# A change to a kernel

A Trainium2 kernel in raw Bass. Each change is traced through the code before it is run; then its result is given, and at the end why.

## The inputs

From the reference program:

~~~python
D_MODEL = 1024
BATCH = 1
SEQ = 512
DEPTH = 1
HEAD_DIM = 64
N_DIFF_HEADS = 4
DIFF_V_DIM = 2 * HEAD_DIM
N_SB_HEADS = 8
DIFF_QK_WIDTH = N_DIFF_HEADS * 2 * HEAD_DIM
DIFF_V_WIDTH = N_DIFF_HEADS * DIFF_V_DIM
SB_WIDTH = N_SB_HEADS * HEAD_DIM
MIX_WIDTH = DIFF_V_WIDTH + SB_WIDTH
QKV_WIDTH = 2 * DIFF_QK_WIDTH + DIFF_V_WIDTH + 3 * SB_WIDTH
QKV_SPLITS = (DIFF_QK_WIDTH, 2 * DIFF_QK_WIDTH, 2 * DIFF_QK_WIDTH + DIFF_V_WIDTH,
              2 * DIFF_QK_WIDTH + DIFF_V_WIDTH + SB_WIDTH,
              2 * DIFF_QK_WIDTH + DIFF_V_WIDTH + 2 * SB_WIDTH)
D_FF = 2816
CONV_WIDTH = 3
N_BUCKETS = 32
MAX_DISTANCE = 128
Q_BLOCK = 128
RMS_EPS = 1e-6
MIX_WIDTH_2 = D_MODEL
NSA_HEADS = MIX_WIDTH_2 // 2 // HEAD_DIM
NSA_KV_HEADS = 2
SWA_HEADS = MIX_WIDTH_2 // 2 // HEAD_DIM
SWA_KV_HEADS = 2
CMP_BLOCK = 32
CMP_STRIDE = 16
CMP_HIDDEN = 256
SEL_BLOCK = 64
SEL_TOPK = 16
SEL_Q_CHUNK = 64
NSA_WINDOW = 512
SWA_WINDOW = 128
BAND_BLOCK = 128
N_NSA_BRANCHES = 3
def setup_inputs(seed=0):
    out = dict(first_inputs(seed))
    for name, value in second_inputs(seed + 1).items():
        if name != "x":
            out[name + "_2"] = value
    return out
def setup_inputs(seed=0):
    import zlib
    import numpy as np
    out = dict(_drawn_inputs(seed))
    spreads = {}
    factors = {'lambda_q1': 3.721,
     'lambda_k1': 2.7,
     'lambda_q2': 64.0,
     'conv_b': 6.533,
     'cmp_k_pos_2': 27.021,
     'cmp_k_b1_2': 64.0,
     'cmp_v_b1_2': 21.551,
     'swa_sinks_2': 6.992}
    for name, (base, spread) in spreads.items():
        noise = np.random.default_rng([zlib.crc32(name.encode()), seed]).standard_normal(out[name].shape)
        drawn = base * np.exp(spread * noise) if base else spread * noise
        out[name] = jnp.asarray(drawn.astype(out[name].dtype))
    for name, factor in factors.items():
        out[name] = (out[name] * factor).astype(out[name].dtype)
    return out
~~~

## The kernel

This version passes the check below. Parts that the changes do not touch are left out, as marked.

~~~python
from contextlib import ExitStack
import math
import numpy as np
import concourse.bass as bass
from concourse import mybir
F32 = mybir.dt.float32
F32R = mybir.dt.float32r
I32 = mybir.dt.int32
ALU = mybir.AluOpType
ACT = mybir.ActivationFunctionType
AX_X = mybir.AxisListType.X
P = 128
T = 512
TB = T // P
D = 1024
KC = D // P
HD = 64
# ... lines 18 to 20 left out
RING = 6
AHEAD = RING - 1
DEEP = 4
# ... lines 24 to 30 left out
CMP_BLOCK, CMP_STRIDE, CMP_HID = 32, 16, 256
NCMP = (T - CMP_BLOCK) // CMP_STRIDE + 1
# ... lines 33 to 77 left out
    order += [U_MIX + (17 + CMP_AT[name] if name in CMP_AT else MIX_AT[name]) for name in FILL2_TASKS]
    return order + [U_WO2 + j for j in WO_ORDER] + list(range(U_UP3, N_UNITS))
MIX_AT = {n: i for i, n in enumerate(("q0", "q1", "q2", "q3", "ks", "kw", "kc", "vc",
                                      "qb0", "qb1", "qb2", "qb3", "kb"))}
CMP_AT = {f"{n}{t}": 4 * s + t for s, n in enumerate(("cmp_k", "cmp_v")) for t in range(4)}
MIX_FIRST = ["ks", "kw", "q0", "q1"]
FILL2_TASKS = (["kc", "vc", "q2"] + [f"cmp_k{t}" for t in range(4)] + ["q3"]
               + [f"cmp_v{t}" for t in range(4)] + ["kb", "qb0", "qb1", "qb2", "qb3"])
ORDER = unit_order()
def fill2_unit(name):
    return U_FILL2 + FILL2_TASKS.index(name)
def chunk_unit(ci):
    return (4 if ci < 4 else 8) + ci
CHUNK_BANK = [4, 5, 7, 6] + [7 - ci % 2 for ci in range(4, 16)]
EVAC2 = [n for n in MIX_FIRST + FILL2_TASKS if n in MIX_AT]
BANK2 = {"ks": 0, "kw": 1, "q0": 2, "q1": 3, "vc": 7}
NAT_BANK = [4, 5, 7, 2]
TURN_ORDER = [[c if kind == "diff" else 4 + c for kind, c in GROUPS1], [0, 1, 2, 3, 4, 6, 5, 7]]
FILL2 = [4] * 48 + [6] * 4 + [0] + [6] * 4 + [0] + [3] * 8 + [0] + [3] * 8 + [0] + [3] * 8
FILL2 = FILL2 + [(0, 4), 0] + [(0, 4), (3, 0)] * 5 + [(3, 12), (12, 6), 6]
def fill2_steps(name):
    return sum(12 if n in CMP_AT else 24 for n in FILL2_TASKS[:FILL2_TASKS.index(name) + 1])
def filled(table, count):
    total = 0
    for n, f in enumerate(table):
        total += sum(f) if isinstance(f, tuple) else f
        if total >= count:
            return n
    raise AssertionError(count)
FILL1 = ([7] * 8 + [8] * 4) * 2 + [7] * 8 + [6] * 4 + [5] * 4 + [4] * 3
FILL1 = FILL1 + [(0, 4)] * 2 + [(3, 4)] * 4 + [(3, 12), (12, 6)]
def turn_steps(g):
    return 4 * (g + 1) + 3 * max(0, g - 1)
NEXT_LATE = {14: 46, 15: 49}
def bucket_runs():
    exact = N_BUCKETS // 2
    runs = [(b, b, b) for b in range(exact)]
    d = np.arange(exact, T)
    large = exact + (np.log(d.astype(np.float32) / exact) / math.log(MAX_DISTANCE / exact)
                     * (N_BUCKETS - exact)).astype(np.int32)
    large = np.minimum(large, N_BUCKETS - 1)
    for b in range(exact, N_BUCKETS):
        at = d[large == b]
        if len(at):
            runs.append((b, int(at[0]), int(at[-1])))
    return runs
def build(nc, weights, x_t, params, rows, table_t, bias_line, out_t):
    with ExitStack() as top:
        def sem(name):
            return top.enter_context(nc.semaphore(name))
        def sb(name, shape, dtype=F32, ctx=top):
            return ctx.enter_context(nc.sbuf_tensor(name, shape, dtype))
        row = sb("row", [P, N_ROW])
        epsc = sb("epsc", [P, 1])
        rcol = sb("rcol", [P, TB])
        sb("gap0", [P, 8])
        w_hi = sb("w_hi", [P, RING, UNIT], F32R)
        with ExitStack() as scope:
            stage = sb("stage", [P, RING, UNIT], ctx=scope)
# ... lines 137 to 143 stand in the diff
        tab = sb("tab", [N_DIFF, N_BUCKETS])
        gates = sb("gates", [P, TB, 3 * N_NSA])
        sb("gap1", [P, 8])
        sq = sb("sq", [P, 2, T])
        rstd = sb("rstd", [P, T])
        tmp = sb("tmp", [P, 2, T])
        with ExitStack() as scope:
            Y2 = sb("Y2", [P, KC, T], ctx=scope)
        H_hi = sb("H_hi", [P, KC, T], F32R)
        H_lo = sb("H_lo", [P, KC, T], F32R)
        with ExitStack() as scope:
            A = sb("A", [P, FC, T], ctx=scope)
            A_hi = sb("A_hi", [P, DEEP, T], F32R, scope)
            A_lo = sb("A_lo", [P, DEEP, T], F32R, scope)
            conv = sb("conv", [P, 2, 2, T], ctx=scope)
        with ExitStack() as scope:
            with ExitStack() as inner:
                kp_hi_flat = sb("kp_hi", [P, 2 * T], F32R, inner)
                kp_lo_flat = sb("kp_lo", [P, 2 * T], F32R, inner)
            L1 = sb("L1", [P, 2, T], ctx=scope)
            scratch = sb("scratch", [P, 2 * T], ctx=scope)
            with ExitStack() as inner:
                C = sb("C", [P, 8, T], ctx=inner)
            with ExitStack() as inner:
                K_f = sb("K_f", [P, 2, T], ctx=inner)
                QF = sb("QF", [P, 6, T], ctx=inner)
                B_f = sb("B_f", [P, T], ctx=inner)
                QB = sb("QB", [P, 4, T], ctx=inner)
            with ExitStack() as inner:
                T_hi = sb("T_hi", [P, KC, T], F32R, inner)
            QK = sb("QK", [P, 16, T], ctx=scope)
            V = sb("V", [P, 2, TB, T], ctx=scope)
            O = sb("O", [P, TB, D], ctx=scope)
            with ExitStack() as inner:
                T_lo = sb("T_lo", [P, KC, T], F32R, inner)
            strip = sb("strip", [P, 8, T], ctx=scope)
            L0 = sb("L0", [P, 2, T], ctx=scope)
            ident_r = sb("ident_r", [P, P], F32R, scope)
            mask_r = sb("mask_r", [P, P], F32R, scope)
            cdist = sb("cdist", [P, P], ctx=scope)
            kc2 = sb("kc2", [P, 64], ctx=scope)
            hid = sb("hid", [P, 2, 2, 2 * NCMP], ctx=scope)
        W, WT = sq, tmp
        line = O[0:N_DIFF, 0, 0:LINE]
        kpair = V[:, 1, 0:2, :]
        def as_windows(t):
            return t[:, 0:16 * 2 * NCMP].rearrange("p (j n) -> p j n", j=16)
        kp_hi, kp_lo = as_windows(kp_hi_flat), as_windows(kp_lo_flat)
        kp = as_windows(scratch)
        def LM(m, n):
            return (L0, L1)[m][:, n % 2, :]
        def hidden(s):
            return QF[0:2 * NCMP, 0, s * CMP_HID:(s + 1) * CMP_HID]
        HOME2 = {"ks": K_f[:, 0, :], "kw": K_f[:, 1, :], "kb": B_f[:, :], "kc": QF[:, 0, :], "vc": QF[:, 1, :]}
        for r in range(4):
            HOME2[f"q{r}"], HOME2[f"qb{r}"] = QF[:, 2 + r, :], QB[:, r, :]
        vc4 = QF[:, 0, :]
        def cmp_L(g):
            return L1[:, g, :]
        def cmp_PT(h):
            return scratch[:, bass.ts(h, P)]
        def swa_strip(h):
            home = V[:, 1, h // 2, :]
            return home[:, (h % 2) * 256:(h % 2 + 1) * 256]
        PS = top.enter_context(nc.psum_tensor("PS", [P, 8, T], F32))
        def pc(name, k, n=1):
            a, _ = PARAMS[name]
            return par[:, a + k:a + k + n]
        loaded = [sem(f"loaded{i}") for i in range(RING)]
        hi_done = sem("hi_done")
        lo_done = sem("lo_done")
        unit_done = sem("unit_done")
        x_loaded = [sem(f"x_loaded{i}") for i in range(4)]
        x0_loaded, w0_loaded, w0_hi, w0_lo, gain_loaded = map(sem, ("x0_loaded", "w0_loaded", "w0_hi", "w0_lo", "gain_loaded"))
        par_loaded, row_loaded, tab_loaded = map(sem, ("par_loaded", "row_loaded", "tab_loaded"))
        const_done = sem("const_done")
        dve_self = sem("dve_self")
        act_self = sem("act_self")
        line_out = sem("line_out")
        out_done = sem("out_done")
        block = top.enter_context(nc.Block())
        y_done = [sem(f"y_done{i}") for i in range(3)]
        unit_end = {}
        _ended = 0
        for _u in range(N_UNITS):
            _last = [(U_DN1, 0), (U_DN2, 1), (U_DN3, 2)]
            _of = [i for d, i in _last if d + FC - 2 <= _u < d + FC]
            if _of:
                unit_end[_u] = (y_done[_of[0]], KC)
            else:
                _ended += 1
                unit_end[_u] = (unit_done, _ended)
        def wait_unit(eng, u):
            done, count = unit_end[u]
            eng.wait_ge(done, count)
        norm_summed = sem("norm_summed")
        norm_log = sem("norm_log")
        norm_inverse = sem("norm_inverse")
        STAT = 6
        norms = []
        class Norm:
            def __init__(self, name, at, kind, src, before=None, stay=(), order=range(KC)):
                self.name, self.at, self.src, self.before, self.stay, self.order = name, at, src, before, stay, order
                self.total = rstd[:, :] if before is None else conv[:, 0, 0, :]
                if before is None and at > 1:
                    self.ready = sem(f"{name}_ready")
                self.fold = kind == "fold"
                self.adds = KC - 1 if self.fold else KC - 3 if kind == "final" else KC - 2
                self.banks = (2, 4) if kind == "final" else (STAT, 2)
                self.passed = 1 if self.fold else 2
                for other in norms:
                    self.passed += other.passes
# ... lines 256 to 261 stand in the diff
                    self.done = sem(f"{name}_done")
                else:
                    self.scaled = sem(f"{name}_scaled")
                if kind == "post":
                    self.x_done = sem(f"{name}_x_done")
            def wait_ready(self, eng, k):
                if self.at == 1:
                    eng.wait_ge(x_loaded[k // 2] if k else x0_loaded, 16)
                elif self.before is None:
                    eng.wait_ge(self.ready, k + 1)
                else:
                    eng.wait_ge(self.before.x_done, k + 1)
            def place(self, k):
                return PS[:, k, :] if k in self.stay else self.src[:, k, :]
        n_attn_pre = Norm("attn_pre", 1, "fold", X)
        n_attn_post = Norm("attn_post", 2, "post", QK, stay=(KC - 1,))
        n_ffn_pre = Norm("ffn_pre", 3, "fold", X, n_attn_post)
        n_ffn_post = Norm("ffn_post", 4, "post", Y2, stay=[k for k in range(KC) if k not in MOVED])
        n_ffn1 = Norm("ffn1", 5, "fold", X, n_ffn_post)
        n_mix = Norm("mix", 6, "fold", X)
        n_ffn2 = Norm("ffn2", 7, "fold", X, order=WO_ORDER)
        n_final = Norm("final", 8, "final", X)
        def halves():
            return [slice(0, T // 2), slice(T // 2, T)]
        def act_square(act, n, k, src):
            if k >= 2:
                act.wait_ge(n.added, max(1, k - 2))
            if n.fold or k < KC - 1:
                act.activation(sq[:, k % 2, :], src, ACT.Square).then_inc(n.squared, 1)
            else:
                for cols in halves():
                    act.activation(sq[:, k % 2, cols], src[:, cols], ACT.Square).then_inc(n.squared, 1)
        def dve_add(dve, n, k):
            dve.wait_ge(n.squared, k + 1)
            if k >= 2:
# ... lines 297 to 321 stand in the diff
                act.activation(rstd[:, cols], PS[:, n.banks[half], cols], ACT.Ln, bias=epsc[:, 0:1]).then_inc(norm_log, 1)
                act.wait_ge(norm_log, count)
                act.activation(rstd[:, cols], rstd[:, cols], ACT.Exp, scale=-0.5).then_inc(norm_inverse, 1)
        def act_fold(act, n, k):
            n.wait_ready(act, k)
            c = n.order[k]
            act.activation(H_hi[:, c, :], X[:, c, :], ACT.Copy, scale=pc(n.name, c)).then_inc(n.hi, 1)
        def act_norm(act, n):
            for k in range(KC):
                act_square(act, n, k, X[:, k, :])
            act_inverse(act, n)
        def dve_fold(dve, n, k):
            dve.wait_ge(n.hi, k + 1)
            c = n.order[k]
            dve.scalar_tensor_tensor(out=H_lo[:, c, :], in0=X[:, c, :], scalar=pc(n.name, c),
                                     in1=H_hi[:, c, :].bitcast(F32), op0=ALU.mult,
                                     op1=ALU.subtract).then_inc(n.done, 1)
# ... lines 339 to 344 stand in the diff
            for part in ([range(units - late), range(units - late, units)] if late else [range(units)]):
                pe.wait_ge(lo_done, u0 + part[-1] + 1)
                for k in range(KC):
                    pe.wait_ge(n.hi, k + 1)
                    c = n.order[k]
                    for j in part:
                        for w in (w_hi, w_lo):
                            pe.matmul(PS[:, j, :], w[:, (u0 + j) % RING, bass.ts(c, P)], H_hi[:, c, :],
                                      start=(k == 0 and w is w_hi), stop=False)
            for j in range(units):
                for k in range(KC):
                    if j == 0:
                        pe.wait_ge(n.done, k + 1)
                    c = n.order[k]
                    m = pe.matmul(PS[:, j, :], w_hi[:, (u0 + j) % RING, bass.ts(c, P)], H_lo[:, c, :],
                                  start=False, stop=(k == KC - 1))
                m.then_inc(unit_done, 1)
        def dve_post(dve, n):
            for half, cols in enumerate(halves()):
                dve.wait_ge(norm_inverse, n.passed - 1 + half)
                dve.scalar_tensor_tensor(out=tmp[:, 0, cols], in0=n.place(0)[:, cols], scalar=pc(n.name, 0),
                                         in1=rstd[:, cols], op0=ALU.mult, op1=ALU.mult).then_inc(n.scaled, 1)
                dve.wait_ge(n.scaled, half + 1)
                add = dve.tensor_tensor(X[:, 0, cols], X[:, 0, cols], tmp[:, 0, cols], ALU.add)
            add.then_inc(n.x_done, 1)
            for k in range(1, KC):
                if k >= 2:
                    dve.wait_ge(n.x_done, k - 1)
                dve.scalar_tensor_tensor(out=tmp[:, k % 2, :], in0=n.place(k), scalar=pc(n.name, k),
                                         in1=rstd[:, :], op0=ALU.mult, op1=ALU.mult).then_inc(n.scaled, 1)
                dve.wait_ge(n.scaled, k + 2)
                dve.tensor_tensor(X[:, k, :], X[:, k, :], tmp[:, k % 2, :], ALU.add).then_inc(n.x_done, 1)
        def split_matmul(pe, out, w_slot, w_cols, h_hi, h_lo, first, last, skip=False):
            a, b = w_hi[:, w_slot, w_cols], w_lo[:, w_slot, w_cols]
            pe.matmul(out, a, h_hi, start=first, stop=False, skip_group_check=skip)
            pe.matmul(out, a, h_lo, start=False, stop=False, skip_group_check=skip)
            return pe.matmul(out, b, h_hi, start=False, stop=last, skip_group_check=skip)
        def pe_chunk(pe, slot, bank, hi=H_hi, lo=H_lo):
            for k in range(KC):
                m = split_matmul(pe, PS[:, bank, :], slot, bass.ts(k, P), hi[:, k, :], lo[:, k, :],
                                 k == 0, k == KC - 1)
            m.then_inc(unit_done, 1)
        def pe_token_unit(pe, u, t, banks, width, free=None):
            for tb in range(TB):
                for kk in range(2):
                    k = 2 * t + kk
                    wh = w_hi[:, u % RING, kk * T:kk * T + width]
                    wl = w_lo[:, u % RING, kk * T:kk * T + width]
                    hh, hl = H_hi[:, k, bass.ts(tb, P)], H_lo[:, k, bass.ts(tb, P)]
                    o = PS[:, banks[tb], 0:width]
                    if free and kk == 0 and tb in free:
                        pe.wait_ge(*free[tb])
                    pe.matmul(o, hh, wh, start=(k == 0), stop=False)
                    pe.matmul(o, hh, wl, start=False, stop=False)
                    m = pe.matmul(o, hl, wh, start=False, stop=(k == KC - 1))
            m.then_inc(unit_done, 1)
        def act_hi(act, u):
            if u < N_UNITS:
                slot = u % RING
                act.wait_ge(loaded[slot], 16 * (u // RING + 1))
                act.activation(w_hi[:, slot, :], stage[:, slot, :], ACT.Copy).then_inc(hi_done, 1)
        def act_next(act, u):
            act_hi(act, u + AHEAD)
        def pool_lo(pool, u):
            slot = u % RING
            pool.wait_ge(hi_done, u + 1)
            for half in range(2):
                cols = bass.ts(half, T)
                lo = pool.tensor_tensor(w_lo[:, slot, cols], stage[:, slot, cols], w_hi[:, slot, cols].bitcast(F32),
                                        ALU.subtract)
# ... lines 415 to 425 left out
        def pe_ffn(pe, inst, u_up, u_dn, norm):
# ... lines 427 to 434 left out
            for f in range(FC - 2):
# ... lines 436 to 438 left out
                for at, m in enumerate(FIRST_ORDER if f == 0 else range(KC)):
                    if f == 0 and at in (2, 4, 6):
                        pe.wait_ge(zs, z0 + 2 * FC - 6 + at)
                    mm = split_matmul(pe, PS[:, m, :], slot, bass.ts(m, P), A_hi[:, f % DEEP, :], A_lo[:, f % DEEP, :],
                                      f == 0, False)
                mm.then_inc(unit_done, 1)
            pe.wait_ge(lo_done, u_dn + FC)
            for m in LAST_ORDER[inst]:
                for f in (FC - 2, FC - 1):
                    if m == LAST_ORDER[inst][0]:
                        pe.wait_ge(a_lo_done, inst * FC + f + 1)
                    mm = split_matmul(pe, PS[:, m, :], (u_dn + f) % RING, bass.ts(m, P), A_hi[:, f % DEEP, :],
                                      A_lo[:, f % DEEP, :], False, f == FC - 1)
                mm.then_inc(y_done[inst], 1)
        def act_ffn(act, inst, u_up, u_dn, convolved):
            g0 = inst * FC
            def split(f):
# ... lines 456 to 458 left out
                act.activation(A_hi[:, f % DEEP, :], A[:, f, :], ACT.Copy).then_inc(a_hi_done, 1)
# ... lines 460 to 492 left out
        def dve_strip(dve, h):
            dve.wait_ge(const_done, 16)
            dve.tensor_scalar(strip[:, h, :], L0[:, 1, :], slope(h), None, ALU.mult).then_inc(strips_done[1], 1)
        def dve_ffn(dve, inst, u_up, u_dn, convolved):
# ... lines 497 to 503 left out
            def split(f):
                dve.wait_ge(a_hi_done, g0 + f + 1)
                dve.tensor_tensor(A_lo[:, f % DEEP, :], A[:, f, :], A_hi[:, f % DEEP, :].bitcast(F32),
                                  ALU.subtract).then_inc(a_lo_done, 1)
# ... lines 508 to 605 left out
        for items in (items1, items2):
            pre, at = 0, 0
            for n, it in enumerate(items):
# ... lines 609 to 611 left out
                it.bank = [(it.map0 + m) % 3 for m in range(len(it.maps))]
# ... lines 613 to 632 left out
        T_PS, PV_PS = 3, 5
# ... lines 634 to 670 left out
        def pe_attn(pe, a, fill=None, per_item=()):
# ... lines 672 to 675 left out
            for n in range(len(items) + 3):
# ... lines 677 to 683 left out
                if it is not None and (it.kind == "diff" or n % 2 == 0):
# ... lines 685 to 688 left out
                    for cols in pieces(it.nk):
                        last = cols.stop == it.nk
                        for x, m in maps:
                            q, k = x.maps[m]
                            mm = pe.matmul(PS[:, x.bank[m], cols], q, k[:, cols], start=True,
                                           stop=(not last or x.kind != "sb"))
                            if last and (x.kind == "soft" or m == 1):
                                mm.then_inc(a.qk_done, 1)
                    if it.kind == "sb":
                        for x, m in maps:
                            pe.matmul(PS[:, x.bank[0], x.nk - P:x.nk], ident_r[:, :], mask_r[:, :],
                                      start=False, stop=True).then_inc(a.qk_done, 1)
                run_fill(early)
                if 2 <= n < len(items) + 2:
# ... lines 703 to 706 left out
                    for kb in range(it.nk // P):
                        mm = pe.transpose(PS[:, T_PS + it.n % 2, bass.ts(kb, P)], W[:, it.n % 2, bass.ts(kb, P)], ident[:, :])
                    mm.then_inc(a.turned, 1)
                run_fill(late)
                if n >= 3:
# ... lines 712 to 715 left out
                    for kb in range(it.nk // P):
                        mm = pe.matmul(PS[:, PV_PS, 0:it.dv], WT[:, it.n % 2, bass.ts(kb, P)], it.v[kb],
                                       start=(kb == 0), stop=(kb == it.nk // P - 1))
                    mm.then_inc(a.pv_done, 1)
                for what in a.hooks["pe"].get(n, []):
                    what(pe)
        def act_attn(act, a, link, after):
            items = a.items
            for n in range(len(items) + 2):
                for what in a.hooks["act0"].get(n, []):
                    what(act)
                if n < len(items) and items[n].kind == "sb":
# ... lines 728 to 734 left out
                    c = link(act.activation(z, PS[:, it.bank[0], 0:it.nk], ACT.Abs))
# ... lines 736 to 757 left out
                if n >= 2:
# ... lines 759 to 762 left out
                    act.activation(WT[:, it.n % 2, 0:it.nk], PS[:, T_PS + it.n % 2, 0:it.nk], ACT.Copy).then_inc(a.wt_ready, 1)
                for what in a.hooks["act"].get(n, []):
                    what(act)
        def dve_attn(dve, a, link, after):
            items = a.items
            for n in range(len(items) + 4):
# ... lines 769 to 782 left out
                if n < len(items):
# ... lines 784 to 790 left out
                    S = PS[:, it.bank[0], 0:it.nk]
                    if it.kind == "sb":
# ... lines 793 to 798 left out
                        dve.tensor_tensor(z, S, z, ALU.subtract).then_inc(a.s_read, 1)
                    else:
                        for m in range(len(it.maps)):
                            dve.tensor_tensor_reduce(
                                out=LM(m, n)[:, 0:it.nk], in0=PS[:, it.bank[m], 0:it.nk], in1=it.bias,
# ... lines 804 to 836 left out
        def pe_turn1(pe, b, g):
            k, bank = TURN_ORDER[b][g], 7
# ... lines 839 to 848 left out
            for i in range(TB):
                mm = pe.transpose(PS[:, bank, bass.ts(i, P)], O[:, i, bass.ts(k, P)], ident[:, :])
                if i == TB - 1:
                    mm.then_inc(o_turned[b], 1)
# ... lines 853 to 856 left out
        def act_turn1(act, b, g):
            act.wait_ge(o_turned[b], g + 1)
            act.activation(turned(b, g)[0], PS[:, 7, :], ACT.Copy).then_inc(o_hi[b], 1)
        def dve_turn1(dve, b, g):
            hi, lo = turned(b, g)
            dve.wait_ge(o_hi[b], g + 1)
            dve.tensor_tensor(lo, PS[:, 7, :], hi.bitcast(F32), ALU.subtract).then_inc(o_split[b], 1)
        def pe_wo1(pe, b, at, groups):
            u, j = (U_WO, U_WO2)[b] + at, WO_ORDER[at]
            for g in groups:
                hi, lo = turned(b, g)
                pe.wait_ge(o_split[b], g + 1)
                cols = bass.ts(TURN_ORDER[b][g], P)
                for x, (w, h) in enumerate(((w_hi, hi), (w_hi, lo), (w_lo, hi))):
                    mm = pe.matmul(PS[:, j, :], w[:, u % RING, cols], h, start=(g == 0 and x == 0),
                                   stop=(g == 7 and x == 2))
                    if g == 7 and x == 2:
                        mm.then_inc(unit_done, 1)
                    yield
        def pe_chunk_steps(pe, u, bank):
            pe.wait_ge(lo_done, u + 1)
            for k in range(KC):
                for x, (w, h) in enumerate(((w_hi, H_hi), (w_hi, H_lo), (w_lo, H_hi))):
                    mm = pe.matmul(PS[:, bank, :], w[:, u % RING, bass.ts(k, P)], h[:, k, :],
                                   start=(k == 0 and x == 0), stop=(k == KC - 1 and x == 2))
                    if k == KC - 1 and x == 2:
                        mm.then_inc(unit_done, 1)
# ... lines 884 to 902 left out
        def pe_mlp(pe, name):
# ... lines 904 to 913 left out
            for j4 in range(4):
                j, cols = 4 * t + j4, slice(j4 * CMP_HID, (j4 + 1) * CMP_HID)
                pe.matmul(o, kp_hi[:, j, :], w_hi[:, u % RING, cols], start=(j == 0), stop=False)
                yield
                pe.matmul(o, kp_hi[:, j, :], w_lo[:, u % RING, cols], start=False, stop=False)
                yield
                mm = pe.matmul(o, kp_lo[:, j, :], w_hi[:, u % RING, cols], start=False, stop=(j == 15))
                if j4 == 3:
                    mm.then_inc(unit_done, 1)
# ... lines 923 to 961 left out
        def head_group(p):
            heads = 1 if GROUPS1[p][0] == "diff" else 2
            k = TURN_ORDER[0][p]
            cols = O[:, :, bass.ts(k, P)]
            done = groups1[p + 1] if p < 7 else len(items1)
            return cols, heads, done
        def pool_head_square(p):
            def what(pool):
                cols, _, done = head_group(p)
                pool.wait_ge(at1.o_done, done)
                z = scratch[:, 0:T].rearrange("p (i d) -> p i d", i=TB)
                pool.tensor_tensor(z, cols, cols, ALU.mult).then_inc(head_sq, 1)
            return what
        def pool_head_scale(p):
            def what(pool):
                cols, heads, _ = head_group(p)
                pool.wait_ge(head_root, p + 1)
                if heads == 1:
                    x = cols
# ... lines 981 to 987 left out
                else:
                    x = cols.rearrange("p i (h d) -> p i h d", h=2)
# ... lines 990 to 1031 left out
        def pe_rcol(pe, n):
            pe.wait_ge(norm_inverse, n.passed)
            for tb in range(TB):
                mm = pe.transpose(PS[:, STAT, bass.ts(tb, P)], rstd[:, bass.ts(tb, P)], ident[:, :])
            mm.then_inc(rcol_turned, 1)
        def dve_rcol(dve, b):
            dve.wait_ge(rcol_turned, b + 1)
            dve.tensor_copy(rcol[:, :], PS[:, STAT, :].rearrange("p (b c) -> p b c", b=TB)[:, :, 0]).then_inc(rcol_done, 1)
# ... lines 1040 to 1059 left out
        def act_windows(s):
            def what(act):
                act.wait_ge(cm["kp"], s + 1)
                act.activation(kp_hi, kp, ACT.Copy).then_inc(cm["kp_hi"], 1)
            return what
        def pool_windows_lo(s):
            def what(pool):
                pool.wait_ge(cm["kp_hi"], s + 1)
                pool.tensor_tensor(kp_lo, kp, kp_hi.bitcast(F32), ALU.subtract).then_inc(cm["kp_lo"], 1)
            return what
        def act_hidden(s):
            def what(act):
                act.wait_ge(cm["raw"], 64)
                wait_unit(act, fill2_unit(("cmp_k3", "cmp_v3")[s]))
                act.activation(hidden(s), PS[0:2 * NCMP, 7, 0:CMP_HID], ACT.Copy).then_inc(cm["mlp"], 1)
            return what
        def pe_hidden(pe):
            pe.wait_ge(cm["mlp"], 2)
            for s in range(2):
                for half in range(2):
                    at = s * CMP_HID + half * P
                    mm = pe.transpose(PS[:, 7, at:at + 2 * NCMP], hidden(s)[:, bass.ts(half, P)],
                                      ident[0:2 * NCMP, 0:2 * NCMP])
            mm.then_inc(cm["pre_t"], 1)
# ... lines 1084 to 1091 left out
        def pe_second(pe):
# ... lines 1093 to 1097 left out
            for i in range(4):
                for g in range(2):
                    for half in range(2):
                        mm = pe.matmul(PS[32 * i:32 * i + NCMP, 7, g * HD:(g + 1) * HD],
                                       hid[:, 1, half, g * NCMP:(g + 1) * NCMP], pc("w2_v", half * HD, HD),
                                       start=(half == 0), stop=(half == 1))
            mm.then_inc(cm["kv"], 1)
# ... lines 1105 to 1108 left out
        def act_second(act):
            act.wait_ge(cm["kv"], 1)
            act.wait_ge(cm["none"], 2)
            for g in range(2):
                rows = slice(g * HD, (g + 1) * HD)
                act.activation(kc2[rows, g * 32:g * 32 + NCMP], PS[rows, 7, P:P + NCMP], ACT.Copy).then_inc(cm["kv_sb"], 1)
            for i in range(4):
                rows = slice(32 * i, 32 * i + NCMP)
                act.activation(vc4.rearrange("p (g i d) -> p g i d", g=2, i=TB)[rows, :, i, :],
                               PS[rows, 7, 0:2 * HD].rearrange("p (g d) -> p g d", g=2), ACT.Copy).then_inc(cm["kv_sb"], 1)
        def pe_cmp_s(half):
            def what(pe):
# ... lines 1121 to 1123 left out
                for r in (2 * half, 2 * half + 1):
                    for i in range(TB):
                        mm = pe.matmul(PS[:, 7, bass.ts(4 * (r % 2) + i, 64)], QF[:, 2 + r, bass.ts(i, P)], kc2[:, :],
                                       start=True, stop=True)
                mm.then_inc(cm["s"], 1)
# ... lines 1129 to 1148 left out
        def dve_cmp_shift(g):
            def what(dve):
# ... lines 1151 to 1158 left out
                dve.tensor_tensor(cmp_logits(g), cmp_logits(g), mx.unsqueeze(2).to_broadcast([P, 16, NCMP]),
                                  ALU.subtract).then_inc(cm["l"], 1)
# ... lines 1161 to 1189 left out
        def pe_cmp_turn(g):
            def what(pe):
# ... lines 1192 to 1195 left out
                for r in range(4):
                    mm = pe.transpose(PS[:, 7, bass.ts(r, P)], cmp_L(g)[:, bass.ts(r, P)], ident[:, :])
                mm.then_inc(cm["t"], 1)
            return what
        def act_cmp_turn(g):
            def what(act):
                act.wait_ge(cm["t"], g + 1)
                act.activation(scratch[:, bass.ts(g, T)], PS[:, 7, :], ACT.Copy).then_inc(cm["pt"], 1)
            return what
        def pe_cmp_pv(pair):
            def what(pe):
# ... lines 1207 to 1209 left out
                for h in (2 * pair, 2 * pair + 1):
                    mm = pe.matmul(PS[:, 7, bass.ts(h % 2, 256)], cmp_PT(h), vc4[:, bass.ts(h // 4, 256)], start=True, stop=True)
                mm.then_inc(cm["pv"], 1)
# ... lines 1213 to 1234 left out
        hook(at2, "pe", at, pe_hidden)
        hook(at2, "act", at + 1, act_gelu)
        hook(at2, "dve0", at + 2, dve_blank_values)
        hook(at2, "pe", at + 3, pe_second)
        hook(at2, "act", at + 4, act_second)
        for half in range(2):
            hook(at2, "dve", at + 3 + half, dve_cmp_blank(half))
            hook(at2, "pe", at + 5 + 3 * half, pe_cmp_s(half))
            hook(at2, "dve", at + 6 + 3 * half, dve_cmp_logits(half))
        for g in range(2):
            hook(at2, "dve", at + 10 + 2 * g, dve_cmp_shift(g))
            hook(at2, "act", at + 11 + 2 * g, act_cmp_exp(g))
            hook(at2, "dve", at + 14 + 2 * g, dve_cmp_probs(g))
            hook(at2, "dve", at + 15 + 2 * g, dve_cmp_weigh(g))
            hook(at2, "pe", at + 17 + 2 * g, pe_cmp_turn(g))
            hook(at2, "act", at + 18 + 2 * g, act_cmp_turn(g))
        for pair in range(4):
            hook(at2, "pe", at + 21 + 2 * pair, pe_cmp_pv(pair))
            hook(at2, "dve", at + 22 + 2 * pair, dve_cmp_add(pair))
        for g in range(6):
            at = filled(FILL2, fill2_steps("qb3") + turn_steps(g)) + 1
            hook(at2, "act0", at, lambda act, g=g: act_turn1(act, 1, g))
            hook(at2, "dve0", at, lambda dve, g=g: dve_turn1(dve, 1, g))
        @block.sync
        def _(sp):
            def load(u0, u1):
                for u in range(u0, u1):
                    if u >= RING:
                        wait_unit(sp, u - RING)
                    sp.dma_start(stage[:, u % RING, :], weights[ORDER[u]]).then_inc(loaded[u % RING], 16)
            first = weights[ORDER[0]]
            sp.dma_start(stage[:, 0, 0:T], first[:, 0:T]).then_inc(w0_loaded, 16)
            sp.dma_start(stage[:, 0, T:UNIT], first[:, T:UNIT]).then_inc(loaded[0], 16)
            sp.dma_start(X[:, 1, :], x_t[:, 1, :]).then_inc(x_loaded[0], 16)
            load(1, 2)
            for pair in range(1, 4):
                sp.dma_start(X[:, 2 * pair:2 * pair + 2, :], x_t[:, 2 * pair:2 * pair + 2, :]).then_inc(x_loaded[pair], 16)
                if pair < 3:
                    load(pair + 1, pair + 2)
            sp.dma_start(par[:, KC:], params[:, KC:]).then_inc(par_loaded, 16)
            sp.dma_start(tab[:, :], table_t).then_inc(tab_loaded, 16)
            sp.dma_start(row[:, :], rows.to_broadcast([P, N_ROW])).then_inc(row_loaded, 16)
            load(4, fill2_unit("kc") + RING)
            sp.wait_ge(qk_evac[1], EVAC2.index("kc") + 1)
            for s in range(2):
                if s == 1:
                    load(fill2_unit("kc") + RING, fill2_unit("vc") + RING + 1)
                    sp.wait_ge(cm["kp"], 1)
                    sp.wait_ge(qk_evac[1], EVAC2.index("vc") + 1)
                for g in range(2):
                    src = QF[g * HD:(g + 1) * HD, s, :]
                    sp.dma_start(kpair[0:HD, g, :], src).then_inc(cm["raw"], 16)
                    sp.dma_start(kpair[HD:P, g, 0:T - 1], src[:, 1:T]).then_inc(cm["raw"], 16)
            load(fill2_unit("vc") + RING + 1, N_UNITS)
            for k in range(KC):
                sp.wait_ge(n_final.scaled, k + 1)
                sp.dma_start(out_t[:, k, :], Y2[:, k, :]).then_inc(out_done, 16)
            sp.wait_ge(out_done, 16 * KC)
        @block.gpsimd
        def _(pool):
            def run(u0, u1):
                for u in range(u0, u1):
                    pool_lo(pool, u)
            pool.memset(ones[:, :], 1.0 / D).then_inc(const_done, 1)
            pool.memset(ident[:, :], 0.0).then_inc(const_done, 1)
            pool.memset(epsc[:, :], EPS).then_inc(const_done, 1)
            pool.memset(strip[:, N_DIFF, 0:P], 0.0).then_inc(const_done, 1)
            pool.wait_ge(const_done, 4)
            pool.affine_select(out=ident[:, :], in_=ident[:, :], compare_op=ALU.not_equal, fill=1.0, base=0,
                               pattern=[[-1, P]], channel_multiplier=1).then_inc(const_done, 1)
            pool.affine_select(out=strip[:, N_DIFF, 0:P], in_=strip[:, N_DIFF, 0:P], compare_op=ALU.is_gt, fill=MASKED,
                               base=0, pattern=[[-1, P]], channel_multiplier=1).then_inc(const_done, 1)
            pool.wait_ge(const_done, 6)
            pool.tensor_copy(ident_r[:, :], ident[:, :]).then_inc(const_done, 1)
            pool.tensor_copy(mask_r[:, :], strip[:, N_DIFF, 0:P]).then_inc(const_done, 1)
            pool.wait_ge(w0_hi, 1)
            pool.tensor_tensor(w_lo[:, 0, 0:T], stage[:, 0, 0:T], w_hi[:, 0, 0:T].bitcast(F32),
                               ALU.subtract).then_inc(w0_lo, 1)
            pool.wait_ge(hi_done, 1)
            pool.tensor_tensor(w_lo[:, 0, T:UNIT], stage[:, 0, T:UNIT], w_hi[:, 0, T:UNIT].bitcast(F32),
                               ALU.subtract).then_inc(lo_done, 1)
            run(1, 2)
            for u in range(2, 5):
                pool.wait_ge(n_attn_pre.done, 2 * u)
                run(u, u + 1)
            run(5, chunk_unit(4) + AHEAD)
            pool_attn(pool, at1)
            run(U_WO + AHEAD, U_UP2 + 12)
            pool.wait_ge(n_ffn1.done, KC)
            di, ci = L0[:, 0, :].bitcast(I32), tmp[:, 0, 0:P].bitcast(I32)
            dist, cd = L0[:, 1, :], cdist[:, :]
            pool.iota(di, pattern=[[-1, T]], base=3 * P, channel_multiplier=1).then_inc(const_done, 1)
            pool.iota(ci.rearrange("p (i c) -> p i c", i=4),
                      pattern=[[P, 4], [-CMP_STRIDE, 32]], base=-(CMP_BLOCK - 1), channel_multiplier=1).then_inc(const_done, 1)
            pool.wait_ge(const_done, 10)
            pool.tensor_copy(dist, di).then_inc(const_done, 1)
            pool.tensor_copy(cd, ci).then_inc(const_done, 1)
            pool.wait_ge(const_done, 12)
            pool.affine_select(out=WT[:, 1, 0:256], in_=dist[:, 256:512], compare_op=ALU.is_ge, fill=FAR,
                               base=P, pattern=[[-1, 256]], channel_multiplier=1).then_inc(const_done, 1)
            pool.wait_ge(const_done, 13)
            pool.affine_select(out=WT[:, 1, 0:256], in_=WT[:, 1, 0:256], compare_op=ALU.is_gt, fill=FAR,
                               base=0, pattern=[[1, 256]], channel_multiplier=-1).then_inc(const_done, 1)
            pool.affine_select(out=dist, in_=dist, compare_op=ALU.is_ge, fill=FAR,
                               base=3 * P, pattern=[[-1, T]], channel_multiplier=1).then_inc(const_done, 1)
            pool.affine_select(out=cd.rearrange("p (i c) -> p i c", i=4),
                               in_=cd.rearrange("p (i c) -> p i c", i=4), compare_op=ALU.is_ge, fill=FAR,
                               base=-(CMP_BLOCK - 1), pattern=[[P, 4], [-CMP_STRIDE, 32]], channel_multiplier=1).then_inc(const_done, 1)
            run(U_UP2 + 12, U_NAT + 3 + AHEAD)
            pool_attn(pool, at2)
            run(U_WO2 + AHEAD, N_UNITS)
        @block.scalar
        def _(act):
            count = [0]
            def link(ins):
                ins.then_inc(act_self, 1)
                count[0] += 1
                return count[0]
            def after(c):
                act.wait_ge(act_self, c)
            act.dma_start(X[:, 0, :], x_t[:, 0, :]).then_inc(x0_loaded, 16)
            act.dma_start(par[:, 0:KC], params[:, 0:KC]).then_inc(gain_loaded, 16)
            act.wait_ge(w0_loaded, 16)
            act.activation(w_hi[:, 0, 0:T], stage[:, 0, 0:T], ACT.Copy).then_inc(w0_hi, 1)
            act.wait_ge(gain_loaded, 16)
            act_fold(act, n_attn_pre, 0)
            act.wait_ge(loaded[0], 16)
            act.activation(w_hi[:, 0, T:UNIT], stage[:, 0, T:UNIT], ACT.Copy).then_inc(hi_done, 1)
            act_fold(act, n_attn_pre, 1)
            act_hi(act, 1)
# ... lines 1365 to 1380 left out
            for ci in range(4):
# ... lines 1382 to 1385 left out
                if ci == 1:
                    act.wait_ge(rcol_done, 1)
                    for tb in range(TB):
                        act.activation(V[:, 1, tb, :], PS[:, tb, :], ACT.Copy,
# ... lines 1390 to 1405 left out
            for at, j in enumerate(WO_ORDER):
                wait_unit(act, U_WO + at)
                act_square(act, n_attn_post, at, PS[:, j, :])
                if at < KC - 1:
                    act.activation(QK[:, j, :], PS[:, j, :], ACT.Copy).then_inc(n_attn_post.ready, 1)
# ... lines 1411 to 1420 left out
            for k, m in enumerate(LAST_ORDER[0]):
                act.wait_ge(y_done[0], k + 1)
                act_square(act, n_ffn_post, k, PS[:, m, :])
                if m in MOVED:
                    act.activation(Y2[:, m, :], PS[:, m, :], ACT.Copy).then_inc(y_moved, 1)
# ... lines 1426 to 1448 left out
            for tb in (3, 0, 1, 2):
                act.activation(V[:, 0, tb, 0:NAT2], PS[:, NAT_BANK[tb], 0:NAT2], ACT.Copy,
# ... lines 1451 to 1471 left out
        def _(pe):
            pe.wait_ge(const_done, 1)
# ... lines 1474 to 1503 left out
            pe.wait_ge(const_done, 8)
# ... lines 1505 to 1543 left out
        def _(dve):
# ... lines 1545 to 1581 left out
            after(link(dve.tensor_tensor(small[:, 0:1], small[:, 5:6], small[:, 4:5], ALU.subtract)))
            after(link(dve.tensor_scalar(small[:, 0:1], small[:, 0:1], LAM_INIT, None, ALU.subtract)))
            dve.wait_ge(const_done, 8)
# ... lines 1585 to 1588 left out
            for k in range(1, n_attn_post.adds + 1):
# ... lines 1590 to 1595 left out
            for k in range(1, n_ffn_post.adds + 1):
# ... lines 1597 to 1633 left out
            for k in range(KC):
                residual(2, n_final, k)
                if 2 <= k <= n_final.adds + 1:
                    dve_add(dve, n_final, k - 1)
            for half, cols in enumerate(halves()):
                dve.wait_ge(norm_inverse, n_final.passed - 1 + half)
                first = dve.scalar_tensor_tensor(out=Y2[:, 0, cols], in0=X[:, 0, cols], scalar=pc("final", 0),
                                                 in1=rstd[:, cols], op0=ALU.mult, op1=ALU.mult)
# ... lines 1642 to 1645 left out
def kernel(**inp):
# ... lines 1647 to 1652 left out
    def by_token(w):
        wide = np.zeros((D, T), f32)
        wide[:, :w.shape[1]] = w
        return wide.reshape(4, 2, P, T).transpose(0, 2, 1, 3).reshape(4, P, UNIT)
    def up(w):
        w = w.reshape(D, 2, FC, P).transpose(0, 2, 1, 3).reshape(D, 2 * FF)
        return chunks(w)
    def pairs(w):
        return w.reshape(D, 2, 4, HD).transpose(0, 2, 1, 3).reshape(D, 8 * HD)
# ... lines 1662 to 1665 left out
    qk = np.stack([a.reshape(D, 4, P) for a in (dq, dk, sq_, sk)], axis=2).reshape(D, 16 * P)
# ... lines 1667 to 1681 left out
    def cols(v):
        return np.asarray(v).reshape(-1, P).T
    params = np.concatenate(
        [cols(inp[n]) for n in ("attn_pre_norm", "attn_post_norm", "ffn_pre_norm", "ffn_post_norm",
# ... lines 1686 to 1704 left out
    return np.ascontiguousarray(out.transpose(2, 1, 0).reshape(1, T, D))
~~~

## The check

Each version is built for the chip and then run in the instruction-level simulator with its race detector on. The run must end, and the outputs must be finite and agree with the reference within bounds. A version can fail by a data race, a semaphore race, a deadlock, NaN or inf, wrong values, a read of memory that it has not written, or a refusal by the build. The simulator fills memory that was never written with NaN and refuses most reads of bytes that still belong to an earlier tile.

## Change 1, to the kernel above

~~~diff
--- before.py
+++ after.py
@@ -137,7 +137,7 @@
         w_lo = sb("w_lo", [P, RING, UNIT], F32R)
         X = sb("X", [P, KC, T])
         par = sb("par", [P, N_PARAMS])
-        ones = sb("ones", [P, P])
+        ones = sb("ones", [P, P], F32R)
         ident = sb("ident", [P, P])
         stat = sb("stat", [P, 4, 8])
         small = sb("small", [P, 64])
@@ -256,6 +256,7 @@
                 self.passes = 1 if self.fold else 2
                 norms.append(self)
                 self.squared = sem(f"{name}_squared")
+                self.total_hi, self.total_lo = sem(f"{name}_total_hi"), sem(f"{name}_total_lo")
                 self.added = sem(f"{name}_added")
                 if kind == "fold":
                     self.hi = sem(f"{name}_hi")
@@ -297,25 +298,38 @@
                 dve.wait_ge(n.added, k - 1)
             dve.tensor_tensor(n.total, sq[:, 0, :] if k == 1 else n.total, sq[:, k % 2, :],
                               ALU.add).then_inc(n.added, 1)
+        def total_part(part):
+            return sq[:, part, :].bitcast(F32R)
+        def act_total(act, n):
+            act.wait_ge(n.added, n.adds)
+            act.activation(total_part(0), n.total, ACT.Copy).then_inc(n.total_hi, 1)
+        def dve_total(dve, n):
+            dve.wait_ge(n.total_hi, 1)
+            dve.tensor_tensor(total_part(1), n.total, sq[:, 0, :], ALU.subtract).then_inc(n.total_lo, 1)
         def pe_stat(pe, n):
+            if n.fold:
+                pe.wait_ge(n.total_lo, 1)
+                for part in range(2):
+                    mm = pe.matmul(PS[:, STAT, :], ones[:, :], total_part(part), start=(part == 0), stop=(part == 1))
+                mm.then_inc(norm_summed, 1)
+                return
             pe.wait_ge(n.added, n.adds)
-            if n.fold:
-                pe.matmul(PS[:, STAT, :], ones[:, :], n.total, start=True, stop=True).then_inc(norm_summed, 1)
-                return
             for bank, cols in zip(n.banks, halves()):
-                pe.matmul(PS[:, bank, cols], ones[:, :], n.total[:, cols], start=True, stop=False)
+                pe.matmul(PS[:, bank, cols], ones[:, :].bitcast(F32), n.total[:, cols], start=True, stop=False)
             for k in range(n.adds + 1, KC - 1):
                 pe.wait_ge(n.squared, k + 1)
                 for bank, cols in zip(n.banks, halves()):
-                    pe.matmul(PS[:, bank, cols], ones[:, :], sq[:, k % 2, cols], start=False, stop=False)
+                    pe.matmul(PS[:, bank, cols], ones[:, :].bitcast(F32), sq[:, k % 2, cols], start=False, stop=False)
             for half, (bank, cols) in enumerate(zip(n.banks, halves())):
                 pe.wait_ge(n.squared, KC + half)
-                pe.matmul(PS[:, bank, cols], ones[:, :], sq[:, (KC - 1) % 2, cols], start=False,
+                pe.matmul(PS[:, bank, cols], ones[:, :].bitcast(F32), sq[:, (KC - 1) % 2, cols], start=False,
                           stop=True).then_inc(norm_summed, 1)
         def pe_warm(pe, count):
             for _ in range(count):
-                pe.matmul(PS[:, 0, 0:P], ones[:, :], ones[:, :], start=True, stop=True)
+                pe.matmul(PS[:, 0, 0:P], ones[:, :].bitcast(F32), ones[:, :].bitcast(F32), start=True, stop=True)
         def act_inverse(act, n):
+            if n.fold:
+                act_total(act, n)
             for half, cols in enumerate([slice(0, T)] if n.fold else halves()):
                 count = n.passed - n.passes + half + 1
                 act.wait_ge(norm_summed, count)
@@ -339,6 +353,7 @@
         def dve_norm(dve, n, wait=True):
             for k in range(1, n.adds + 1):
                 dve_add(dve, n, k)
+            dve_total(dve, n)
             if wait:
                 dve.wait_ge(norm_inverse, n.passed)
         def pe_first(pe, n, u0, units, late=0):
~~~

### Trace

1. The hunks, in order.
   - `ones` changes from F32 to F32R, same shape [P, P] and same bytes.
   - Each `Norm` gains two semaphores, `total_hi` and `total_lo`, so 16 more over eight norms.
   - New `total_part`, `act_total` and `dve_total` write `sq[:, 0, :]` and `sq[:, 1, :]` through F32R views and read `n.total`.
   - `pe_stat` for a fold waits on `total_lo` and issues two F32R matmuls into `PS[:, STAT, :]` (bank 6). For post and final norms only the stationary operand becomes `ones[:, :].bitcast(F32)`.
   - `pe_warm` uses bitcast views of `ones`.
   - `act_inverse` calls `act_total` first for a fold.
   - `dve_norm` calls `dve_total` after its adds and before the optional wait.

2. Who writes `ones`? `pool.memset(ones[:, :], 1.0 / D).then_inc(const_done, 1)` is unchanged and now writes an F32R output. The value is 2^-10, which any reduced mantissa holds exactly, so the bitcast reads see the same number as before. PE still waits `pe.wait_ge(const_done, 1)`, and its later `pe.wait_ge(const_done, 8)` covers all eight early increments. Is a memset with an F32R output legal? The kernel already has Pool instructions with F32R outputs: `pool.tensor_copy(ident_r[:, :], ident[:, :])` and the `w_lo` subtracts. No printed memset has one, though, and `ident_r` and `mask_r` are filled as F32 first and then copied. The Trainium skill does not say whether memset takes that dtype. This stays a residual risk, not a fault shown by a line.

3. The adds of a fold: `self.adds` = KC - 1 = 7. Trip k=1 reads `sq[:, 0]` and `sq[:, 1]`; k=2 reads slot 0; k=6 reads slot 0; k=7 reads slot 1 and raises `added` to 7. `act_total` waits `act.wait_ge(n.added, n.adds)`, i.e. 7. `dve_add` k=7 itself waits `added` >= 6, so at 7 every reader of slot 0 has completed. The earlier ACT write of slot 0, square 6, was seen by DVE through `dve.wait_ge(n.squared, k + 1)`. The overwrite of slot 0 is therefore ordered against both its readers and its earlier writer.

4. Is `n.total` complete when ACT and DVE read it? For a fold it is `rstd` in five cases: `before is None` for attn_pre, mix and ffn2, while ffn_pre and ffn1 have a `before` and use `conv[:, 0, 0, :]`. ACT has `added` >= 7. DVE reads the same buffer after its own add 7; program order alone does not make a read-after-write safe on VectorE, as the Trainium skill warns for two consecutive ops. Here `dve.wait_ge(n.total_hi, 1)` stands between them, and `total_hi` rises only after ACT saw `added` at 7. The read is covered.
   Correction to the count above: three folds use `rstd` and two use `conv`.

5. The second half, `dve_total`, writes `sq[:, 1, :]` while reading `n.total` and `sq[:, 0, :]`. Slot 1 was last read by add 7, complete by the same chain, and last written by square 7, which add 7 waited for. Input slot 0 is read as F32 from bytes that ACT wrote as F32R; `total_hi` orders that. Both inputs are SBUF tensors starting at partition 0, so no quadrant mismatch arises.

6. On PE, `pe.wait_ge(n.total_lo, 1)` implies `total_hi`, since DVE waited for it. Part 0 has start=True, stop=False; part 1 has start=False, stop=True. Output is 512 fp32 columns, one bank. `mm.then_inc(norm_summed, 1)` fires once, matching `self.passes = 1`; `count = n.passed - n.passes + half + 1` is unchanged. Both operands are F32R and both parts were written through F32R outputs. The removed wait was on `n.added`, and `total_lo` implies it. The bank's occupancy is as before, except that the write comes later.

7. What overwrites these buffers next? ACT then writes `rstd` with Ln, after `act.wait_ge(norm_summed, count)`. That follows the last matmul, hence `total_lo`, hence DVE's read of the total. The next norm's squares 0 and 1 carry no wait of their own, but they sit behind the preceding `act_inverse` on ACT, which waited for the matmuls that read both slots. MATMULs complete in program order, so one increment covers the pair.
   `conv` for ffn_pre and ffn1 is next written in the feed-forward stage, which needs up-projection results; those lines are left out.

8. `W = sq` in attention. Could DVE reach a write of `W` while PE still reads the parts, when `dve_norm` was called with wait=False? The printed attention stages take scores that PE produces after the projection, and DVE reads them from PSUM after PE's `qk_done`. PE issues those after the fold's statistic, completions on PE being in order. The exact waits are left out.

9. Does the new DVE wait close a cycle? DVE now stalls on `total_hi`; ACT raises it on reaching `act_inverse`, needing only `added` 7, which DVE supplied before stalling. In `act_norm` the squares precede `act_inverse` with nothing between. `act_total` does not wait on PE. PE then needs only `total_lo`. A cycle would need ACT to depend, between the squares and the inverse, on DVE work after `dve_norm`; the printed `act_norm` has none. The calls for each fold are left out, so whether every fold goes through `dve_norm` cannot be read directly.

10. Does a post or final norm meet `dve_total` and wait for a `total_hi` that never comes? The DVE stream handles those by `for k in range(1, n_attn_post.adds + 1)`, the same for `n_ffn_post`, and the `residual(2, n_final, k)` loop with `dve_add`. None calls `dve_norm` in a printed line, and `act_inverse` guards `act_total` with `n.fold`. No stall follows there.

11. Numbers: hi is the rounded total and lo the rounded remainder, and both are multiplied by an exact power of two, so the sum keeps more precision than the hi part alone. It uses the split already applied to the weights and activations. Space is unchanged. Sixteen more semaphores count against the 256 on the core, of which some are reserved; the full total cannot be formed.

12. Weighing: no printed line gives a race, a stall or a wrong value. The riskiest new access is `act_total` overwriting `sq[:, 0, :]`, closed by `act.wait_ge(n.added, n.adds)`; its later reuse is closed by the `norm_summed` wait. The remaining doubts are the F32R memset at the build and the left-out callers. The forecast is a pass.

Verdict before the run: it passes the check (chance of passing: 71 in 100).

### Result

The version was refused by the build.

~~~text
AssertionError: memset: ap has dtype dt.float32r, which MEMSET cannot write (the compiler back end fails NEFF generation with NCC_IXCG864, an ISA check); memset a float32 bitcast of the access pattern instead, ap.bitcast(dt.float32), which fills it with the constant's float32 bits (a float32r matmul truncates the low 12 mantissa bits of whatever the tile holds)
  line 1717, in kernel: build(nc, *args)
  line 1308, in build: @block.gpsimd
  line 1313, in _: pool.memset(ones[:, :], 1.0 / D).then_inc(const_done, 1)
~~~

## Trying a fix

Steps 2 and 12 already held this doubt. The message settles it: the first `pool.memset(ones[:, :], 1.0 / D)` now has a float32r output, which MEMSET cannot write. The repair must fill the same bytes through a float32 view and leave `ones` F32R for the fold matmuls. No other printed memset has an F32R output.

~~~diff
--- before.py
+++ after.py
@@ -1311,5 +1311,5 @@
                 for u in range(u0, u1):
                     pool_lo(pool, u)
-            pool.memset(ones[:, :], 1.0 / D).then_inc(const_done, 1)
+            pool.memset(ones[:, :].bitcast(F32), 1.0 / D).then_inc(const_done, 1)
             pool.memset(ident[:, :], 0.0).then_inc(const_done, 1)
             pool.memset(epsc[:, :], EPS).then_inc(const_done, 1)
~~~

The memset now has a float32 output, the form the message itself names. The value 2^-10 has zero low mantissa bits, so the F32R matmul reads it exactly, and `const_done` still counts the same write. A second fault may have been hidden: `total_part` is a bitcast view of an F32 tensor, which the build may judge differently, and the left-out callers of `dve_norm` and `act_inverse` remain unseen. These weigh less than the closed fault. Chance of passing: 77 in 100.

The patched version was refused by the build.

~~~text
DOES NOT COMPILE: [INTERNAL_ERROR] [NCC_INLA001] Unhandled exception with message: === BIR verification failed ===
Reason: Instruction output is consumed by FP32r matmult I-4129 but is not rounded to FP32r
Instruction: I-1548
Opcode: Activation
Instruction Source: (Activation: I-1548)Source Kernel "kernel:"File "kernel.py",line 291
Output index: 0
Argument AP:
Access Pattern: [[1024,128],[1,512]]
Offset: 0
Memory Location: {sq}@SB<0,88064>(128x4096)#Internal DebugInfo: <sq||[128, 2, 512]>
[cut]
~~~

### A second try, on top of the first

The first fault is gone; another that it hid now shows. The message, cut at its end, names an Activation at line 291, offset 0 of `sq`, 512 columns: the F32 square in `act_square`. FP32r matmult I-4129 reads those bytes through `total_part`. `act_total` does overwrite them with F32R output, but the verifier still objects to the earlier F32 writer of that memory location. The bitcast view of `sq` set this off. A repair must give the parts a location with F32R writers only. `stage` and `w_lo` already likely share bytes under two names so; a tensor freed before `sq` does the same without space. The float32 memset of `ones`, also consumed by the F32R matmul, may be the same slip: a rounding copy from an overlaid F32 tensor covers it.

~~~diff
--- before.py
+++ after.py
@@ -138,4 +138,6 @@
         X = sb("X", [P, KC, T])
         par = sb("par", [P, N_PARAMS])
+        with ExitStack() as scope:
+            ones_f = sb("ones_f", [P, P], ctx=scope)
         ones = sb("ones", [P, P], F32R)
         ident = sb("ident", [P, P])
@@ -145,4 +147,6 @@
         gates = sb("gates", [P, TB, 3 * N_NSA])
         sb("gap1", [P, 8])
+        with ExitStack() as scope:
+            total_parts = sb("total_parts", [P, 2, T], F32R, scope)
         sq = sb("sq", [P, 2, T])
         rstd = sb("rstd", [P, T])
@@ -218,4 +222,5 @@
         par_loaded, row_loaded, tab_loaded = map(sem, ("par_loaded", "row_loaded", "tab_loaded"))
         const_done = sem("const_done")
+        ones_set = sem("ones_set")
         dve_self = sem("dve_self")
         act_self = sem("act_self")
@@ -300,5 +305,5 @@
                               ALU.add).then_inc(n.added, 1)
         def total_part(part):
-            return sq[:, part, :].bitcast(F32R)
+            return total_parts[:, part, :]
         def act_total(act, n):
             act.wait_ge(n.added, n.adds)
@@ -306,5 +311,5 @@
         def dve_total(dve, n):
             dve.wait_ge(n.total_hi, 1)
-            dve.tensor_tensor(total_part(1), n.total, sq[:, 0, :], ALU.subtract).then_inc(n.total_lo, 1)
+            dve.tensor_tensor(total_part(1), n.total, total_part(0).bitcast(F32), ALU.subtract).then_inc(n.total_lo, 1)
         def pe_stat(pe, n):
             if n.fold:
@@ -1311,5 +1316,7 @@
                 for u in range(u0, u1):
                     pool_lo(pool, u)
-            pool.memset(ones[:, :].bitcast(F32), 1.0 / D).then_inc(const_done, 1)
+            pool.memset(ones_f[:, :], 1.0 / D).then_inc(ones_set, 1)
+            pool.wait_ge(ones_set, 1)
+            pool.tensor_copy(ones[:, :], ones_f[:, :]).then_inc(const_done, 1)
             pool.memset(ident[:, :], 0.0).then_inc(const_done, 1)
             pool.memset(epsc[:, :], EPS).then_inc(const_done, 1)
~~~

Both FP32r operands now have only F32R writers under their own names, on the same addresses, so the space total stays. The copy raises `const_done` where the memset did, so its counts stand; one semaphore is added. The ordering of the `sq` bytes is that of steps 3, 5 and 7, since only names change. Risks are an ordering fault in left-out callers, now first met by the race detector, and a verifier that compares addresses, which the `stage` and `w_lo` overlay speaks against. Chance of passing: 80 in 100.

The patched version passed the check.

The run confirms that the build accepts the version and that the check passes; it was not run on a chip. The patch cures both refusals for the check, at the price of one semaphore, a wait and a copy on Pool. For the parts it changes the tensor that the accesses name, not the instructions, their waits or the bytes: `act_square` still writes those addresses as F32, and `act_total` and `dve_total` write the rounded parts over them before the matmuls, as in the refused version. So this hunk meets the verifier's rule on the named tensor and mends no wrong value, and the second try's "location with F32R writers only" holds for the name `total_parts`, not for its addresses. The second try says the float32 memset of `ones` may be "the same slip": no run refused it, and no run tested that hunk alone. The first try's "must fill the same bytes through a float32 view" is false, since `pool.tensor_copy` now fills `ones`.

## Why change 1 failed

The rule for `ones` comes from the first message: the dtype of the access pattern decides whether MEMSET may write it, and the value plays no part. Before the change the line was protected because `ones` was F32.

The runs showed a second rule. The compiler back end wants what an FP32r matmul consumes to be rounded to FP32r, and it named the square in `act_square` as the output that was not. That `act_total` writes the first part through an F32R view, after the last reader of the square, did not satisfy it. Before the change no FP32r matmul was printed that read `sq`: `pe_stat` used `n.total` and `sq` as F32, with F32 `ones`.

In the patched version the parts are read from `total_parts`, a tensor declared F32R whose printed writers are `act_total` and `dve_total`. It lies where `sq` does, so the waits that ordered those bytes still order them.

On a chip. The build refuses this version, so no program exists and nothing reaches a chip.

The trace in hindsight. Step 2 went wrong. It quoted the failing line, asked "Is a memset with an F32R output legal?", noted that "No printed memset has one", and then closed with "This stays a residual risk, not a fault shown by a line." It counted `tensor_copy` and `tensor_tensor` outputs as evidence for a different instruction. The printed code held at most a hint the other way, which the step itself noted: `mask_r` and `ident_r` are each filled through an F32 tensor and then copied. It was no proof, since an `affine_select` stands between the memset and the copy and `ident` is also used as F32. Step 12 then forecast a pass over that open question.

Steps 3 and 5 judged the accesses to `total_part(0)` by ordering, and the orderings they name hold in the patched version too. Step 6 took it as enough that "both parts were written through F32R outputs". The second run shows that this was not enough for the build: `act_square` also writes `sq`, as F32. The printed code held a hint here as well, since `w_lo` is an F32R tensor laid over the F32 tensor `stage`, with no F32R view of `stage` for the matmuls to read.

To carry over. When a tensor or a view becomes float32r, check every instruction that writes it, memset first: here the build refuses a memset on a float32r access pattern, and it refuses an FP32r matmul on a bitcast view of a tensor that an Activation fills as F32. A tensor declared F32R and laid over the F32 one, written by rounding instructions, is a form that the build accepts.
